# A change to a kernel

A Trainium2 kernel in Tile. Each change is traced through the code before it is run; then its result is given, and at the end why.

## The inputs

From the reference program:

~~~python
D_MODEL = 1024
BATCH = 1
SEQ = 2048
DEPTH = 1
DEC_BATCH = 8
DEC_SEQ = 8
PAST_LEN = 4096
PAGE_SIZE = 128
HEAD_DIM = 64
ATT_HEADS = (D_MODEL // 2) // HEAD_DIM
ATT_KV_HEADS = ATT_HEADS // 4
ATT_GROUP = ATT_HEADS // ATT_KV_HEADS
WINDOW = 128
ATT_BLOCK = WINDOW
ROPE_THETA = 10000.0
GLA_HEADS = 4
GLA_DK = (D_MODEL // 4) // GLA_HEADS
GLA_DV = (D_MODEL // 2) // GLA_HEADS
GLA_RANK = 16
GLA_GATE_TEMP = 16.0
GLA_CHUNK = 16
D_FF = 4 * D_MODEL
ATT_WIDTH = ATT_HEADS * HEAD_DIM
KV_WIDTH = ATT_KV_HEADS * HEAD_DIM
GLA_KW = GLA_HEADS * GLA_DK
GLA_VW = GLA_HEADS * GLA_DV
MIX_WIDTH = ATT_WIDTH + GLA_VW
IN_WIDTH = ATT_WIDTH + 2 * KV_WIDTH + 2 * GLA_KW + 2 * GLA_VW + GLA_RANK
EPS = 1e-6
kernel_name = "hymba_swa_sink_gla_sandwich_step"
_drawn_inputs = setup_inputs
def setup_inputs(seed: int = 0) -> dict:
    key = jax.random.key(seed)
    ks = jax.random.split(key, 20)
    nrm = jax.random.normal
    f32 = jnp.float32
    return {
        "x_prompt": nrm(ks[0], (BATCH, SEQ, D_MODEL), f32),
        "x_sample": nrm(ks[1], (DEC_BATCH, DEC_SEQ, D_MODEL), f32),
        "cache_k": nrm(ks[2], (DEPTH, DEC_BATCH, WINDOW, ATT_KV_HEADS, HEAD_DIM), f32),
        "cache_v": nrm(ks[3], (DEPTH, DEC_BATCH, WINDOW, ATT_KV_HEADS, HEAD_DIM), f32),
        "state_gla": nrm(ks[4], (DEPTH, DEC_BATCH, GLA_HEADS, GLA_DK, GLA_DV), f32),
        "w_in": nrm(ks[5], (DEPTH, D_MODEL, IN_WIDTH), f32) * D_MODEL ** -0.5,
        "w_gk2": nrm(ks[6], (DEPTH, GLA_RANK, GLA_KW), f32) * GLA_RANK ** -0.5,
        "b_gk": 0.02 * nrm(ks[7], (DEPTH, GLA_KW), f32),
        "g_gla": 1.0 + 0.05 * nrm(ks[8], (DEPTH, GLA_DV), f32),
        "sinks": 0.5 * nrm(ks[9], (DEPTH, ATT_HEADS), f32),
        "w_out": nrm(ks[10], (DEPTH, MIX_WIDTH, D_MODEL), f32) * MIX_WIDTH ** -0.5,
        "g_mix_pre": 1.0 + 0.05 * nrm(ks[11], (DEPTH, D_MODEL), f32),
        "g_mix_post": 1.0 + 0.05 * nrm(ks[12], (DEPTH, D_MODEL), f32),
        "g_ffn_pre": 1.0 + 0.05 * nrm(ks[13], (DEPTH, D_MODEL), f32),
        "g_ffn_post": 1.0 + 0.05 * nrm(ks[14], (DEPTH, D_MODEL), f32),
        "w_up": nrm(ks[15], (DEPTH, D_MODEL, D_FF), f32) * D_MODEL ** -0.5,
        "w_down": nrm(ks[16], (DEPTH, D_FF, D_MODEL), f32) * D_FF ** -0.5,
    }
def setup_inputs(seed=0):
    import zlib
    import numpy as np
    out = dict(_drawn_inputs(seed))
    spreads = {}
    factors = {'b_gk': 6.329, 'sinks': 8.0}
    for name, (base, spread) in spreads.items():
        noise = np.random.default_rng([zlib.crc32(name.encode()), seed]).standard_normal(out[name].shape)
        drawn = base * np.exp(spread * noise) if base else spread * noise
        out[name] = jnp.asarray(drawn.astype(out[name].dtype))
    for name, factor in factors.items():
        out[name] = (out[name] * factor).astype(out[name].dtype)
    return out
~~~

## The kernel

This version passes the check below. Parts that the changes do not touch are left out, as marked.

~~~python
from collections import deque
from contextlib import ExitStack
from itertools import chain, cycle, islice
import numpy as np
import concourse.bass as bass
import concourse.tile as tile
from concourse import mybir
from concourse.masks import make_identity
from concourse._compat import with_exitstack
F32 = mybir.dt.float32
F32R = mybir.dt.float32r
U8 = mybir.dt.uint8
# ... lines 13 to 17 left out
P = 128
D = 1024
KT = D // P
T = 2048
NB = T // P
# ... lines 23 to 25 left out
HD = 64
# ... lines 27 to 30 left out
NTILE = NB + 1
A_W = 768
A_N = 384
G_W = 1552
# ... lines 35 to 50 left out
G_EARLY, G_LATE = (3, 0), (1, 2)
# ... lines 52 to 58 left out
G_ORDER = (3, 0, 1, 2)
# ... lines 60 to 62 left out
B_ORDER = (*(j + b for j in range(4) for b in (0, 4)), NB, *(j + b for j in range(4) for b in (8, 12)))
def _level_tables(n, seg, levels):
    p = np.arange(n)
    k, t = p[:, None], p[None, :]
    same = (k // seg) == (t // seg)
    cols, masks = [], []
    for b in levels:
        start = t // (2 * b) * (2 * b)
        right = (t % (2 * b)) >= b
        cols.append(np.where(right, (k >= start + b) & (k <= t), (k > t) & (k < start + b)))
        mask = ((k // (2 * b)) == (t // (2 * b))) & ((k % (2 * b)) < b)
        masks.append(mask[:, right[0]])
    cols.append(same & (k <= t))
# ... lines 76 to 91 left out
    _, suf, msk = _level_tables(P, P, LEVELS)
# ... lines 93 to 112 left out
def f32(ap):
    return ap.bitcast(F32)
class InOrder:
    def __init__(self, tc, engine):
        self.tc, self.engine, self.last = tc, engine, None
    def __getattr__(self, name):
        call = getattr(self.engine, name)
        def queued(*a, **k):
            ins = call(*a, **k)
            if self.last is not None:
                how = mybir.DependencyInfo(mybir.DependencyClass.NoSync, mybir.DependencyReason.DATA)
                self.tc.add_manual_dep(ins.ins, self.last, how, reason="in order")
            self.last = ins.ins.name
            return ins
        return queued
@with_exitstack
def hybrid_step_kernel(ctx: ExitStack, tc: tile.TileContext, I, O):
# ... lines 130 to 138 left out
    nc.scalar.preload_act_table_set("natural_log_exp_and_others")
    def rows(i):
        return min(P, NTOK - i * P)
    def x_rows(i):
        return xp[i * P : (i + 1) * P, :] if i < NB else xs
    def y_rows(i):
        return yp[i * P : (i + 1) * P, :] if i < NB else ys
    te, ac, dv = (InOrder(tc, engine) for engine in (nc.tensor, nc.scalar, nc.vector))
    def open_pool(name, side="left"):
# ... lines 148 to 154 stand in the diff
    ps = ctx.enter_context(tc.tile_pool(name="ps", bufs=1, space=PSUM))
    cpool = ctx.enter_context(tc.tile_pool(name="cpool", bufs=1))
    dpool = ctx.enter_context(tc.tile_pool(name="dpool", bufs=1, space=DRAM))
    mix_d = [dpool.tile([P, KT, rows(i)], F32, name=f"mix_d{i}") for i in range(NTILE)]
    xt_d = [dpool.tile([P, 2, KT, rows(i)], F32, name=f"xt_d{i}") for i in range(NTILE)]
    h_d = [dpool.tile([P, 7, KT // 2, BT], F32, name=f"h_d{sb}") for sb in range(NSB)]
    s_d = [[dpool.tile([P, 7, BT], F32, name=f"s_d{sb}_{fc}") for fc in range(NFC)] for sb in range(NSB)]
    t_d = [dpool.tile([P, 4, 512], F32, name=f"t_d{fc}") for fc in range(NFC)]
    sm_d = dpool.tile([P, NFC, 2, 2 * NS], F32, name="sm_d")
    new_d = {name: dpool.tile([NS, P], F32, name=f"new_{name}") for name in "kv"}
    x1_d = [dpool.tile([rows(i), D], F32, name=f"x1_d{i}") for i in range(NTILE)]
# ... lines 166 to 179 left out
    def folded(out, p_, scalar=nc.scalar, vector=nc.vector):
        scalar.activation(out, p_[NS:], AF.Copy)
        vector.tensor_tensor(out, out, p_[:NS], op=ALU.add)
        return out
    def split_copy(hi, lo, src, vector=nc.vector):
        nc.scalar.activation(hi, src, AF.Copy)
        vector.tensor_tensor(lo, src, f32(hi), op=ALU.subtract)
    def split_gained(wh, wl, raw, k):
        g = gcol[:, k : k + 1]
        ac.activation(wh, raw, AF.Copy, scale=g)
        dv.scalar_tensor_tensor(wl, raw, g, f32(wh), op0=ALU.mult, op1=ALU.subtract)
    def load_raw(stg, k, c0, n, name, tag="w_raw", bufs=2):
        raw = stg.tile([P, n], F32, tag=tag, name=f"{name}_raw{k}", bufs=bufs)
        nc.sync.dma_start(raw, w_in[k * P : (k + 1) * P, c0 : c0 + n])
        return raw
    def three(ps, lh, ll, rh, rl, first, last, engine=nc.tensor):
        engine.matmul(ps, lh, rh, start=first, stop=False)
        engine.matmul(ps, lh, rl, start=False, stop=False)
        engine.matmul(ps, ll, rh, start=False, stop=last)
# ... lines 199 to 204 left out
    def open_gw(chunks):
        p_ = open_pool(f"g_w{chunks[0]}", "right")
        for c in chunks:
            gw[c] = (p_, *(p_.tile([P, KT, G_PAD[c]], F32R, tag=f"w{c}{u}", name=f"wg{c}_{u}") for u in range(2)))
        return p_
    def load_gw(c, k, *stage):
        return c, k, load_raw(sp, k, A_W + G_AT[c], g_width(c), f"wg{c}", *stage)
    def split_gw(c, k, raw):
        hi, lo = (t[:, k, : g_width(c)] for t in gw[c][1:])
        if c in G_LATE:
            split_gained(hi, lo, raw, k)
            return
        nc.gpsimd.tensor_tensor(raw, raw, gcol[:, k : k + 1].to_broadcast([P, g_width(c)]), op=ALU.mult)
        ac.activation(hi, raw, AF.Copy)
        nc.gpsimd.tensor_tensor(lo, raw, f32(hi), op=ALU.subtract)
# ... lines 220 to 234 left out
    def load_x(i):
        xs_in[i] = x = sp.tile([P, D], F32, tag="x", name=f"x_{i}", bufs=2)
# ... lines 237 to 241 left out
    def x_half(i, h, kind="d"):
# ... lines 243 to 245 left out
        kk = slice(h * 4, h * 4 + 4)
# ... lines 247 to 249 left out
        hi, lo = (t[:, kk, :n] for t in xTs[i])
        return (
            lambda: ac.activation(hi, pt[:, :, :n], AF.Copy),
            lambda: dv.tensor_tensor(lo, pt[:, :, :n], f32(hi), op=ALU.subtract),
        )
    def x_norm(i):
        n = rows(i)
        for u in range(2):
            stores.append((xt_d[i][:, u], f32(xTs[i][u][:, :, :n])))
        junk = sp.tile([P, D], mybir.dt.bfloat16, tag="kc", name=f"junk_{i}", bufs=1)
        ssq = sp.tile([P, 1], F32, tag="ssq", name=f"ssq_{i}", bufs=2)
        ac.activation(junk[:n], xs_in[i][:n], AF.Square, accum_out=ssq[:n])
        return lambda: rsqrt_mean(sp, rstd_all[:n, i : i + 1], ssq[:n], n, D, vector=dv)
# ... lines 263 to 266 left out
    def project(i, c, kind="a", wide=0):
        n = rows(i)
        xh, xl = xTs[i]
        p_ = bank([P, 512], kind, f"proj_{i}_{c}")
        proj[i, c] = p_
        cc = slice(c * A_N, (c + 1) * A_N)
        order = [(k, u) for u in range(3) for k in range(wide)] + [(k, u) for k in range(wide, KT) for u in range(3)]
        for k, u in order:
            x, w = ((xh, wh), (xh, wl), (xl, wh))[u]
            te.matmul(
                p_[:n, :A_N], x[:, k, :n], w[:, k, cc], start=k + u == 0, stop=k == KT - 1 and u == 2
# ... lines 278 to 281 left out
    def take_first(i):
        n = rows(i)
        qks[i] = sp.tile([P, 10, HD], F32, tag="qk", name=f"qk_{i}", bufs=2)
        scaled(qks[i].rearrange("p h d -> p (h d)")[:n, :A_N], i, proj.pop((i, 0))[:n, :A_N])
    def take_rest(i):
        n = rows(i)
        p_ = proj.pop((i, 1))
        w = 640 - A_N
        scaled(qks[i].rearrange("p h d -> p (h d)")[:n, A_N:640], i, p_[:n, :w])
        vps = p_[:n, w:A_N]
# ... lines 292 to 299 left out
        if i == NB - 1:
            vo = sp.tile([P, P], F32, tag="kc", name="vo", bufs=1)
            scaled(vo, i, p_[:n, w:A_N])
            stores.append((O["v_win_prompt"][0, 0].rearrange("w h d -> w (h d)"), vo))
        rs = rstd_all[:n, i : i + 1]
        return lambda: dv.scalar_tensor_tensor(vl, vps, rs, f32(vh), op0=ALU.mult, op1=ALU.subtract)
    def rotate(i, engine=nc.gpsimd):
        n = rows(i)
        qk, rope = qks.pop(i), ropes.pop(i)
# ... lines 309 to 328 left out
    half_of = slice(HD), slice(HD, P)
    def heads_T(i):
        n, rot = rows(i), rots.pop(i)
        if i == NB - 1:
            stores.append((O["k_win_prompt"][0, 0].rearrange("w h d -> w (h d)"), rot[:, 4].rearrange("p r d -> p (r d)")))
        if i == NB:
            for name, new in (("k", rot[:, 4].rearrange("p r d -> p (r d)")), ("v", vals[i])):
                stores.append((new_d[name], new[:NS]))
# ... lines 337 to 349 left out
        ks = sp.tile([P, 2, 2, P], F32R, tag="kh", name=f"kh_{i}", bufs=2)
        kl = sp.tile([P, 2, 2, P], F32R, tag="kl", name=f"kl_{i}", bufs=2)
        ac.activation(qs[0][half_of[0]], pq[half_of[0]], AF.Copy, scale=-0.125)
        for r in range(2):
            ac.activation(ks[half_of[r], r, 1, :], pk[half_of[r]], AF.Copy)
            if i > 0:
                nc.gpsimd.tensor_copy(ks[half_of[1 - r], r, 1, :], f32(ks[half_of[r], r, 1, :]))
            else:
                ac.activation(ks[half_of[1 - r], r, 1, :], pk[half_of[r]], AF.Copy)
        if i > 0:
            nc.gpsimd.tensor_copy(ks[:, :, 0, :], f32(heads[i - 1][1][:, :, 1, :]))
            nc.gpsimd.tensor_copy(kl[:, :, 0, :], f32(heads[i - 1][2][:, :, 1, :]))
        heads[i] = qs, ks, kl
        def lo(r):
            dv.tensor_tensor(kl[half_of[r], r, 1, :], pk[half_of[r]], f32(ks[half_of[r], r, 1, :]), op=ALU.subtract)
# ... lines 365 to 368 left out
        return {
            "lo0": lambda: lo(0),
            "hi1": lambda: ac.activation(qs[1][half_of[1]], pq[half_of[1]], AF.Copy, scale=-0.125),
            "lo1": lambda: lo(1),
        }
    def unit(i, r, jj, mo):
# ... lines 375 to 382 left out
        qs, ks, kl = heads[i]
        kh, kl = (t[:, r].rearrange("p a k -> p (a k)")[:, 2 * P - nk :] for t in (ks, kl))
# ... lines 385 to 421 left out
        both, hi, lo = ([v[:, r, u] for v in vs] for u in (slice(2), 0, 1))
        both = [v.rearrange("p u d -> p (u d)") for v in both]
        out = mo[rr, jj * 2 : jj * 2 + 2].rearrange("p j q -> p (j q)")
        if nkt == 1:
            te.matmul(av[:HD], hi[0], ph[:, 0], start=True, stop=False)
            te.matmul(av[:HD], hi[0], pl[:, 0], start=False, stop=False)
            te.matmul(av[:HD], lo[0], ph[:, 0], start=False, stop=True)
            yield
            ac.activation(out, av[:HD], AF.Copy)
        else:
            te.matmul(av, both[0], ph[:, 0], start=True, stop=False)
            for kt in range(2):
                te.matmul(av[:HD], hi[kt], pl[:, kt], start=False, stop=False)
# ... lines 435 to 440 left out
        if (r, jj) == (1, 1):
            stores.append((mix_d[i][:, 0:4, :], mo))
        yield
    def sample_unit(c, r, cached, kcs, mo):
        yield
        qs, kns = heads[NB]
        rr = slice(r * HD, (r + 1) * HD)
# ... lines 448 to 456 left out
        for b4 in range(4):
            b = c * 4 + b4
            lq = qs[rr, b].rearrange("p j t -> p (j t)")
            o_ = slice(b4 * 32, b4 * 32 + 32)
# ... lines 461 to 489 left out
        for b4 in range(4):
            o_ = slice(b4 * 32, b4 * 32 + 32)
# ... lines 492 to 497 left out
        if (c, r) == (1, 1):
            stores.append((mix_d[NB][:, 0:4, :], mo))
# ... lines 500 to 506 left out
    def projecting(i, xT, chunks, act=nc.scalar):
        n = rows(i)
        for c in chunks:
            p_ = bank([P, 512], "a", f"gproj_{i}_{c}")
            _, wh, wl = gw[c]
            products = ((xT[1], wh), (xT[1], wl)) if i == NB else ((xT[0], wh), (xT[0], wl), (xT[1], wh))
            for k in range(KT):
                for u, (x, w) in enumerate(products):
                    te.matmul(
                        p_[:, : g_width(c)], x[:, k, :], w[:, k, : g_width(c)],
# ... lines 517 to 529 left out
    def load_consts():
        raw = [gp_pool.tile([P, G_W], F32, tag="gp", name=f"c_raw{u}", bufs=2) for u in range(2)]
# ... lines 532 to 535 left out
        at = [0]
# ... lines 537 to 558 left out
    def run(products, n=None):
        deque(products if n is None else islice(products, n), 0)
    def start():
        nonlocal sink
        raws = {}
        def raw(c, k):
            tag, bufs = stages[(c * KT + k) % len(stages)]
            raws[c, k] = load_raw(sp, k, c * A_N, A_N, f"wa{c}", tag, bufs)
        def split(c, k):
            cc = slice(c * A_N, (c + 1) * A_N)
# ... lines 569 to 637 left out
        te.matmul(pj, sel, sinkj, start=True, stop=True)
        ac.activation(sinkp, pj, AF.Copy)
        run(fill, A_LEAD)
    def split_some(n):
        for _ in range(min(n, len(weights))):
            c, k, raw, stage = weights.popleft()
# ... lines 644 to 646 left out
    early, late = (deque((c, k) for c in cs for k in range(KT)) for cs in (G_EARLY, G_LATE))
# ... lines 648 to 666 left out
    for i in range(NB):
# ... lines 668 to 699 left out
        for u in range(4):
# ... lines 701 to 704 left out
            later = next(queue)
            next(later)
            run(fill, A_FILL[u][0])
            next(behind, None)
            next(behind, None)
            run(fill, A_FILL[u][1])
            if u < 2 and new:
                hi, todo[f"x{u}"] = x_half(i + 3, u)
                hi()
            elif u == 2:
                todo.update(heads_T(i + 1))
            do(u, "X")
            run(fill, A_FILL[u][2])
# ... lines 718 to 725 left out
            behind, now, ahead = now, ahead, later
# ... lines 727 to 729 left out
    fill = chain(fill, *(projecting(t, gxTs[t], G_LATE, ac) for t in G_FIRST))
    for n in range(4):
        later = next(queue, None)
# ... lines 733 to 736 left out
        run(fill, 10)
# ... lines 738 to 742 left out
        if later:
            next(later)
        run(fill, 13)
# ... lines 746 to 751 left out
        behind, now, ahead = now, ahead, later
    next(behind)
    run(fill, 8)
    run(behind)
    store()
    run(fill)
# ... lines 758 to 776 left out
    befores, afters = places("before", [P, 2, P]), places("after", [P, 2, P])
    qks = places("qk", [P, 2, 2, P], 2)
    zts, lhs, lls = places("zt", [P, 256], 2), places("lh", [P, 256], 2, F32R), places("ll", [P, 256], 2, F32R)
    def x_place(name, shape=(P, KT, P), kind=F32R):
        return [sp.tile(list(shape), kind, tag=f"gx{u}", name=f"gx{u}_{name}", bufs=2) for u in range(2)]
    x_first = x_place(G_NEXT[0])
# ... lines 783 to 809 left out
        for _ in range(S_WAIT[0] if i == NB else 1):
# ... lines 811 to 847 left out
    def leveled(xk, xq, dec, qk, l, b, n):
        dl, dr = halves(dec[:, :, l, :], b)
        if xk is not None:
            nc.vector.tensor_tensor(halves(xk[:, :, l, :n], b)[0], dl, halves(qk[:, :, 0, :], b)[0], op=ALU.mult)
        qr = halves(qk[:, :, 1, :], b)[1]
        for r in range(2):
            rr = slice(r * HD, (r + 1) * HD)
# ... lines 855 to 857 left out
    def level_sums(before, after, dec, l, b):
        left, right = halves(dec[:, :, l, :], b)
        (bl, br), al = halves(before, b), halves(after, b)[0]
# ... lines 861 to 878 left out
    def finish_out(i, og_src, sg, n, kind):
# ... lines 880 to 891 left out
        for _ in range(S_WAIT[1] if i == NB else 1):
# ... lines 893 to 896 left out
        if i == NB - 1:
            hi, lo = late_mix
            nc.vector.tensor_copy(hi, pt)
            nc.vector.tensor_tensor(lo, pt, f32(hi), op=ALU.subtract)
        else:
            mo = next(mos)
            nc.scalar.activation(mo[:, :, :n], pt[:, :, :n], AF.Copy)
            nc.sync.dma_start(mix_d[i][:, 4:8, :], mo[:, :, :n])
    def decayed(i, gp):
        assert (i, 3) in projected
        parts = yield from decays(i, gp, P)
# ... lines 908 to 911 left out
        before, after = next(befores), next(afters)
        nc.vector.tensor_copy(before, tT)
        nc.gpsimd.memset(after, 0.0)
        pre[i] = *parts[1:], before, after
    def gla(i, gp, og=iter(())):
        assert {(i, 0), (i, 1)} <= projected
        lh, ll, before, after = pre.pop(i)
# ... lines 919 to 922 left out
        deque(og, 0)
        kd = next(kds)
        e_ = bank([P, 256], "d", f"es_{i}")
        te.matmul(e_, suf, lh, start=True, stop=False)
        te.matmul(e_, suf, ll, start=False, stop=True)
        ex = nc.scalar.activation(kd, e_, AF.Exp, scale=1.0 / 16)
        nc.gpsimd.tensor_tensor(kd, kd, gp[:, 256:512], op=ALU.mult)
        with tc.issue_after(ex.ins):
            sg = gate(i, gp, P)
        at = AT
        put_diagonal(i, at, gp, P)
        for l, b in enumerate(LEVELS):
            level_sums(before, after, dec, l, b)
            leveled(XK if l else None, XQ, dec, qk, l, b, P)
        yield G_FILL[1], 2
        following = decayed(i + 1, gps[i + 1]) if i < NB - 1 else iter(())
# ... lines 939 to 942 left out
        for l0 in range(0, NL, 2):
# ... lines 944 to 946 left out
            for l in range(l0, min(l0 + 2, NL)):
                for g in range(2):
                    hh = slice(2 * g, 2 * g + 2)
# ... lines 950 to 953 left out
                    for u, uu in enumerate(half_of):
# ... lines 955 to 966 left out
            for l in range(l0, min(l0 + 2, NL)):
                if l == NL - 1:
                    for g in range(2):
                        hh = slice(2 * g, 2 * g + 2)
                        nc.scalar.activation(at[:HD, hh, HD:], gm[half_of[g], l - l0, hh], AF.Copy)
                    continue
                for u, uu in enumerate(half_of):
                    put_level(at[uu, :, uu], gm[uu, l - l0, :, u * 32 : u * 32 + 32], msk[uu, l, u * 32 : u * 32 + 32], LEVELS[l], HD)
        So, Sn = S[i % 2], S[(i + 1) % 2]
        for g in range(2):
            for r in range(2):
                rr, cc = slice(r * HD, (r + 1) * HD), slice(r * P, (r + 1) * P)
                nc.vector.scalar_tensor_tensor(
                    Sn[rr, g, cc], So[rr, g, cc], dec[rr, g, NL, P - 1 : P], ds[rr, g],
# ... lines 981 to 984 left out
        for g in range(2):
            hh = slice(2 * g, 2 * g + 2)
# ... lines 987 to 992 left out
        ogs_of[i] = og = finish_out(i, lambda h: o_[:, h, :], sg, P, "e")
        if i == NB - 1:
            yield from og
# ... lines 996 to 1000 left out
    def gla_sample(gp):
# ... lines 1002 to 1006 left out
        _, lh, ll = yield from decays(i, gp, NS, "b")
# ... lines 1008 to 1022 left out
        for l, b in enumerate(S_LEVELS):
            leveled(s_xk, s_xq, s_dec, qk, l, b, NS)
        for r in range(2):
            rr = slice(r * HD, (r + 1) * HD)
# ... lines 1027 to 1033 left out
        for l, b in enumerate(S_LEVELS):
# ... lines 1035 to 1041 left out
        for g in range(2):
            oe = bank([P, 2, NS], "b", f"s_oe{g}")
            for b in range(DB):
                bb = slice(b * DT, (b + 1) * DT)
# ... lines 1046 to 1049 left out
            for b2 in range(DB // 2):
# ... lines 1051 to 1055 left out
                for u in range(2):
                    for r, rr in enumerate(half_of):
                        h = 2 * g + r
                        te.matmul(ds[rr, u], s_kx[:, u, rr], gv[:, h * P : (h + 1) * P], start=True, stop=True)
                dst = s0[:, b2 * 2 : b2 * 2 + 2, :]
                nc.vector.tensor_tensor(dst, dst, ds, op=ALU.add)
            nc.sync.dma_start(O["gla_sample"][0, :, 2 * g : 2 * g + 2].rearrange("b h k v -> (h k) b v"), s0)
            if g == 0:
                nc.sync.dma_start(s0, state[1])
                for _ in range(S_WAIT[2]):
                    yield
        yield
        ob = bank([P, 4, P], "b", "s_ob")
# ... lines 1069 to 1076 stand in the diff
        nc.sync.dma_start(f32(m[:, 0, :ks, :n]), mix_d[i][:, :ks])
        if i == NB:
            split_copy(m[:, 1, :, :NS], m[:, 1, :, NS:], f32(m[:, 0, :, :NS]))
            return m[:, 1], None
        split_copy(m[:, 1, :ks, :n], m[:, 2, :ks, :n], f32(m[:, 0, :ks, :n]))
        parts = [[m[:, u, k, :n] for k in range(ks)] for u in (1, 2)]
        if i == NB - 1:
# ... lines 1084 to 1093 stand in the diff
                    products = [(mh[:, k], w) for w in wo[k]]
                else:
                    products = (mh[k], wo[k][0]), (mh[k], wo[k][1]), (ml[k], wo[k][0])
                for u, (x, w) in enumerate(products):
                    te.matmul(p_, x, w[:, cc], start=k + u == 0, stop=k == KT - 1 and u == len(products) - 1)
                    yield
            banks.append(p_)
    def out_proj(i):
        banks = []
        for _ in out_projecting(nc.tensor, i, banks):
            pass
        return banks
    def load_wo(ks, c):
        parts = [gw[c][0].tile([P, 3, D], F32R, tag=f"w{c}{u}", name=f"wo{u}_{c}") for u in range(2)]
        if len(ks) == 2:
            late_mix.extend(t[:, 2, :512].rearrange("p (h t) -> p h t", h=4) for t in parts)
        for n, k in enumerate(ks):
            wo[k] = [t[:, n, :] for t in parts]
            raw = raws[k % 4]
            if k < 4:
                for r in range(2):
                    e0 = r * 256 + k * HD
                    nc.sync.dma_start(raw[r * HD : (r + 1) * HD], w_out[e0 : e0 + HD, :])
            else:
                nc.sync.dma_start(raw, w_out[k * P : (k + 1) * P, :])
            split_copy(*wo[k], raw)
            yield
    def products():
        xT = {G_NEXT[0]: load_T(G_NEXT[0], x_first)}
# ... lines 1123 to 1129 stand in the diff
                        next(loads, None)
# ... lines 1131 to 1151 stand in the diff
    gps[NB] = gp_s
    for i in range(NB):
        parts = [gla(i, gps[i], ogs_of.pop(i - 1, iter(())))]
        if i == 0:
            parts = [(n or (12, True) for n in decayed(i, gps[i])), *parts]
        for n, free in chain.from_iterable(parts):
            deque(islice(fill, n // 2), 0)
            for _ in range(free):
                next(side, None)
            deque(islice(fill, n - n // 2), 0)
        if i == 0:
            side = gla_sample(gp_s[:NS])
    deque(fill, 0)
# ... lines 1165 to 1169 left out
    H = {}
    def h_place(sb, p):
        H[p] = [h_pools[p].tile([P, KT // 2, BT], F32R, tag=f"h{p}{u}", name=f"H{p}{u}_{sb}", bufs=1) for u in range(2)]
    def open_pools(to, names, label, side="left"):
        to.update({name: open_pool(f"{label}_{name}", side) for name in names})
    def close_pools(pools, names=None):
        for name in list(pools)[::-1] if names is None else names[::-1]:
            pools.pop(name).release()
# ... lines 1178 to 1180 left out
    open_pools(U, ("raw", "xs", "ah", "al", "bh", "bl", "st1", "t"), "u")
# ... lines 1182 to 1190 left out
    gpost, gpre = (t_place(u, [P, D], name) for u, name in enumerate(("gpost", "gpre")))
    for t, name in ((gpost, "g_mix_post"), (gpre, "g_ffn_pre")):
        nc.sync.dma_start(t, I[name][0].partition_broadcast(P))
    def load_x(i, sync=nc.sync):
        if i == B_ORDER[-1]:
            x = s_first[:, 4:6].rearrange("p a t -> p (a t)")
            return x, sync.dma_start(x, x_rows(i))
        x = R["x"].tile([P, D], F32, tag="x", name=f"bx_{i}", bufs=2)
        return x, sync.dma_start(x[: rows(i)], x_rows(i))
# ... lines 1200 to 1207 stand in the diff
        at, pair = B_ORDER.index(i), i in B_ORDER[-2:]
        x = res_x.pop(i, None) or load_x(i)[0]
        ssq = ends[at % 2]
        if i == B_ORDER[-1]:
            x1 = s_second[:, 4:6].rearrange("p a t -> p (a t)")
        else:
            x1 = hs_pool.tile([P, D], F32, tag=f"h{at % 2}", name=f"x1_{i}", bufs=1)
        if i == NB:
            banks = [folded(x1[:NS, c * 512 : (c + 1) * 512], p_) for c, p_ in enumerate(banks)]
# ... lines 1217 to 1219 left out
        for c in range(2):
            cc = slice(c * 512, (c + 1) * 512)
            scalar.activation(junk[:n, cc], banks[c][:n], AF.Square, accum_out=ssq[:n, c : c + 1])
        vector.tensor_tensor(ssq[:n, 0:1], ssq[:n, 0:1], ssq[:n, 1:2], op=ALU.add)
        rs = ssq[:, 3:5]
        rsqrt_mean(edge, rs[:n, 0:1], ssq[:n, 0:1], n, D, vector=vector)
        yield
        for c in range(2):
            cc = slice(c * 512, (c + 1) * 512)
            vector.scalar_tensor_tensor(
                x1[:n, cc], banks[c][:n], rs[:n, 0:1], gpost[:n, cc], op0=ALU.mult, op1=ALU.mult
# ... lines 1231 to 1235 left out
        rsqrt_mean(edge, rs[:n, 1:2], ssq[:n, 2:3], n, D, vector=vector)
# ... lines 1237 to 1240 left out
        q = slice(j * P, (j + 1) * P)
        if pair:
            sums[i] = t_place(0, [P, 2, BT], "ht_last") if second else s_second[:, 2:4]
        elif i < NB and not second and i:
            sums_place(sb, j)
        for h in range(2):
            kk = slice(h * 4, h * 4 + 4)
            if kinds is None:
                pt = next_bank("cdce", f"xnT_{i}_{h}")
            else:
                pt = bank([P, 512], kinds[h], f"xnT_{i}_{h}")
# ... lines 1252 to 1254 left out
            if i == NB:
                split_copy(xsT[:, kk, :NS], xsT[:, kk, NS:], pt[:, :, :NS], vector)
                continue
            if pair:
# ... lines 1259 to 1262 left out
            if sb == 0 and not second:
                split_copy(H[h + 1][0][:, :, q], H[h + 1][1][:, :, q], pt, vector)
        if pair:
            part = slice(2, 3) if second else slice(0, 2)
# ... lines 1267 to 1269 left out
        if pair and second:
            (a0, a1), (a6, a2) = ([sums[u][:, h] for h in range(2)] for u in B_ORDER[-2:])
# ... lines 1272 to 1278 left out
        if i == NB or not second or pair:
# ... lines 1280 to 1282 left out
        kept = slice(2 * (sb == 0), 7)
        sync.dma_start(h_d[sb][:, kept, :, q], ht[:, kept])
    h_raws = {}
    def fetch_h(sb, p, staged=False):
# ... lines 1287 to 1291 left out
        for u, raw in enumerate(h_raws[p]):
            sy.dma_start(raw, h_d[sb][:, p - 1, 2 * u : 2 * u + 2])
    def split_h(p, staged=None):
        if staged is not None:
            h_place(staged, p)
        for u, raw in enumerate(h_raws.pop(p)):
            split_by(ac, dv, *(t[:, 2 * u : 2 * u + 2] for t in H[p]), raw)
    raws, halves_ = {}, {}
    def load_up(g):
# ... lines 1301 to 1303 left out
        raws[g] = [
            (hs_pool if other else U["raw"]).tile(
                [P, KT // 2, FC], F32, tag=f"{'h' if other else 'raw'}{c}", name=f"raw{c}_{g}", bufs=1
# ... lines 1307 to 1309 left out
        for c, raw in enumerate(raws[g]):
            sy.dma_start(raw, src[:, 4 * c : 4 * c + 4])
    def split_by(scalar, vector, hi, lo, src):
        scalar.activation(hi, src, AF.Copy)
        vector.tensor_tensor(lo, src, f32(hi), op=ALU.subtract)
    def split_up(g, which, scalar=ac, vector=dv):
# ... lines 1316 to 1319 left out
        split_by(scalar, vector, *parts, raws[g][which][:, :, :w])
    def quarters(g):
        return [[raw[:, :, u * P : (u + 1) * P] for u in range(2)] for raw in raws[g]]
# ... lines 1323 to 1325 left out
        dv.tensor_tensor(t[:, :, 0], a21, a22, op=ALU.add)
        dv.tensor_tensor(t[:, :, 1], a11, a21, op=ALU.subtract)
    def sums_24(g):
        (a11, a21), (a12, a22) = quarters(g)
        t = sums[g]
        dv.tensor_tensor(t[:, :, 0], t[:, :, 0], a11, op=ALU.subtract)
        dv.tensor_tensor(t[:, :, 1], a12, t[:, :, 0], op=ALU.subtract)
    def split_sums(g, n):
        halves_[g, n] = parts = [
# ... lines 1335 to 1343 stand in the diff
            split_up(0, 1, nc.scalar, nc.vector)
            (a11, a21), (a12, a22) = quarters(0)
            halves_[0, 13] = [
                U[f"s13{u}"].tile([P, KT // 2, 2, P], F32R, tag="s", name=f"s13{u}_0", bufs=1) for u in "hl"
            ]
            nc.vector.tensor_tensor(a22, a21, a22, op=ALU.add)
            nc.vector.tensor_tensor(a21, a11, a21, op=ALU.subtract)
            for n_, src in enumerate((a22, a21)):
                split_by(nc.scalar, nc.vector, *(t[:, :, n_] for t in halves_[0, 13]), src)
            nc.vector.tensor_tensor(a22, a22, a11, op=ALU.subtract)
            nc.vector.tensor_tensor(a12, a12, a22, op=ALU.subtract)
    res = residual(*early.pop(0), sync=sy)
    run(res, 5)
    mh, ml = mixes.pop(B_ORDER[-1], None) or load_mix(B_ORDER[-1])
    last_banks = [next_bank("aabb", f"out_{B_ORDER[-1]}_{c}") for c in range(2)]
    for k in range(KT):
        for c in range(2):
            for u, (x, w) in enumerate(((mh[k], wo[k][0]), (mh[k], wo[k][1]), (ml[k], wo[k][0]))):
                te.matmul(
                    last_banks[c], x, w[:, c * 512 : (c + 1) * 512], start=k + u == 0, stop=k == KT - 1 and u == 2,
                    skip_group_check=True,
                )
    for p_ in w_pools[::-1]:
        p_.release()
# ... lines 1368 to 1372 left out
    run(res)
    res_11 = residual(*early.pop(0), ac, dv, te, sy)
    run(res_11, 3)
    fetch_h(0, 6)
    s_first, s_second = (U[f"st{u}"].tile([P, 7, BT], F32, tag="st", name=f"st_{u}", bufs=1) for u in range(2))
    res_x[B_ORDER[-1]] = load_x(B_ORDER[-1], sy)[0]
# ... lines 1379 to 1381 left out
    run(res_11, 1)
# ... lines 1383 to 1386 left out
    res = residual(B_ORDER[-1], last_banks, ac, dv, te, sy, "ec")
    def weight(g, p, u, k):
# ... lines 1389 to 1392 left out
        return t[:, k, (slice(P), slice(P, FC), slice(FC))[cols]]
    t_raws, first_sums = {}, sum(g < NFC for g, _ in SUM_AT)
    def load_down(k):
        fc, half = divmod(k, 2)
        t_raws[k] = t = t_place(half, [P, 2, 2, FC], f"t_{k}")
        cols = slice(half * FC, (half + 1) * FC)
# ... lines 1399 to 1401 left out
    def sum_down(g, at):
        if (g, at) not in SUM_AT:
# ... lines 1404 to 1406 left out
        t = t_raws.pop(k).rearrange("p u c d -> p (u c) d")
# ... lines 1408 to 1412 left out
    def squared(t, src=None):
        ac.activation(t, t if src is None else src, AF.Relu)
        ac.activation(t, t, AF.Square)
    kept = []
    def up(g, before):
# ... lines 1418 to 1420 left out
        X, Z, Y, V = (bank([P, BT], kind, f"u{kind}_{g}") for kind in ("ab"[first], "c", "ba"[first], "de"[g % 2]))
        sam = bank([P, BT], "b", f"sam_{fc}") if sb == 0 else None
        for p in UP_FIRST if first else UP_ORDER:
            if 0 < p < 8:
                out = {1: X, 2: X, 5: Z, 3: Z, 7: V, 4: V, 6: Y}[p]
                hi, lo = H[p]
                for k in range(KT // 2):
                    for u, (a, b) in enumerate(((0, hi), (0, lo), (1, hi))):
                        te.matmul(
                            out, weight(g, p, a, k), b[:, k], start=p in (1, 5, 7, 6) and k + u == 0,
                            stop=k == KT // 2 - 1 and u == 2, skip_group_check=True,
# ... lines 1432 to 1434 left out
            elif sb == 0 and p < 9:
                sample_up(fc, p // 8, sam)
            if p == 1:
# ... lines 1438 to 1443 left out
                if g != NFC:
                    deque(before, 0)
# ... lines 1446 to 1449 left out
                elif more:
                    sums_13(g + 1)
                if g == 1:
                    run(res)
# ... lines 1454 to 1458 left out
            elif p == 5:
                if g % NFC != 1:
                    ac.activation(s[:, 3], Z, AF.Copy)
                if first:
                    run(res, 1)
                    split_h(3)
            elif p == 7:
# ... lines 1466 to 1471 left out
                if first:
                    run(res, 1)
                elif more:
                    split_sums(g + 1, 13)
            elif p == 0 and first:
                run(res_11)
                load_up(1)
                run(res, 1)
            elif p == 0 and more:
                split_up(g + 1, 0)
            elif p == 6:
# ... lines 1483 to 1487 left out
                elif more:
                    sums_24(g + 1)
            elif p == 3:
# ... lines 1491 to 1494 left out
                if first:
                    split_up(1, 0)
                    run(res, 1)
            elif p == 8 and sb == 0:
                both = U["sam"].tile([P, FC], F32, tag="sam", name=f"both_{fc}", bufs=1)
                ac.activation(both, sam[:, :FC], AF.Copy)
                if first:
                    run(res, 1)
            elif p == 2:
                squared(s[:, 0], X)
                if first:
# ... lines 1506 to 1509 left out
                    for n, src in enumerate((a22, a12)):
# ... lines 1511 to 1513 left out
            elif p == 9 and sb == 0:
# ... lines 1515 to 1520 left out
        if first:
            sums_13(1)
            split_sums(1, 13)
            run(res, 1)
            sums_24(1)
            split_sums(1, 24)
        if g == NFC:
            deque(before, 0)
# ... lines 1529 to 1540 left out
        def end():
# ... lines 1542 to 1549 left out
            else:
                kept.append(s)
        return end()
    def sample_up(fc, c, sam):
        for k in range(KT // 2):
            for u in range(2):
                te.matmul(
                    sam[:, :FC], xsT[:, 4 * c + k, :], weight(fc, 8 * c, u, k), start=c + k + u == 0,
                    stop=c == 1 and k == KT // 2 - 1 and u == 1, skip_group_check=True,
# ... lines 1559 to 1568 left out
    def down_place(n, which):
        home, tag = ((("raw", "raw0"), ("xs", "x"), ("h", "h1"), ("bh", "w")), (("raw", "raw1"), ("h", "h0"), ("ah", "w"), ("bl", "w")))[which][n % 4]
# ... lines 1571 to 1573 left out
    def down_fetch(n):
# ... lines 1575 to 1578 left out
        raw_parts[n] = [f32(lo) for hi, lo in parts[n]]
# ... lines 1580 to 1587 left out
    def down_split(n, scalar=ac, vector=dv):
        if n < len(units):
            for (hi, lo), raw in zip(parts[n], raw_parts.pop(n)):
                split_by(scalar, vector, hi, lo, raw)
    end = iter(())
# ... lines 1593 to 1595 left out
    deque(end, 0)
    close_pools(U, ["t", "s13h", "s13l", "sam", "t13", "s24h", "s24l"])
    close_pools(U, ["st0"])
    for p in H_LATE[::-1]:
        h_pools.pop(p).release()
# ... lines 1601 to 1607 left out
    def squares(i, src, dd, out):
        junk = Dp["j"].tile([P, D], mybir.dt.bfloat16, tag="junk", name=f"fjunk_{i}_{dd.start}", bufs=1)
        ac.activation(junk[: rows(i), dd], src, AF.Square, accum_out=out)
    one, two = slice(0, 512), slice(512, D)
    x1s = {}
    def load_x1(i):
        if i >= 12 and i < NB:
            x1s[i] = Dp["lx"].tile([P, D], F32, tag=f"lx{i % 4}", name=f"lx1_{i}", bufs=1)
        else:
            x1s[i] = Dp["x1"].tile([P, D], F32, tag="x1", name=f"fx1_{i}", bufs=6)
        sy.dma_start(x1s[i][: rows(i)], x1_d[i])
    def finish(i, fi):
        n = rows(i)
        ssq = Dp["n"].tile([P, 1], F32, tag="fssq", name=f"fssq_{i}", bufs=2)
        squares(i, fi[:n], slice(0, D), ssq[:n])
        rs = Dp["n"].tile([P, 1], F32, tag="frs", name=f"frs_{i}", bufs=2)
        rsqrt_mean(Dp["n"], rs[:n], ssq[:n], n, D, vector=dv)
# ... lines 1625 to 1627 left out
        add(fi[:n], fi[:n], x1s.pop(i)[:n])
# ... lines 1629 to 1631 left out
    def prepare_last(i, j, fi):
        x1 = x1s.pop(i)
        ssq = Dp["n"].tile([P, 4], F32, tag="lssq", name=f"lssq_{i}", bufs=4)
        squares(i, fi[:, two], two, ssq[:, 1:2])
        fg = Dp["fa"].tile([P, D], F32, tag=f"f{j}", name=f"lfg_{i}", bufs=1)
        dv.tensor_tensor(fg[:, two], fi[:, two], gpost[:, two], op=ALU.mult)
        dv.tensor_scalar(ssq[:, 2:3], ssq[:, 1:2], 1.0 / D, EPS, op0=ALU.mult, op1=ALU.add)
        ending[i] = x1, fg, ssq
        yield
    def finish_last(i, fi):
# ... lines 1642 to 1644 left out
        ac.activation(ssq[:, 3:4], ssq[:, 0:1], AF.Ln, scale=1.0 / D, bias=ssq[:, 2:3])
# ... lines 1646 to 1653 left out
    def gather(sb, p, j, f, p_):
        a, b = sb * 8 + j, sb * 8 + 4 + j
        for i, at, home in ((a, 1, "fa"), (b, 6, "fb")):
            if p == at:
                f[i] = Dp[home].tile([P, D], F32, tag=f"f{j}", name=f"f_{i}", bufs=1)
        fa, fb = f.get(a), f[b]
        if p == 6:
            ac.activation(fb[:, two], p_, AF.Copy)
            yield 0.1
        elif p == 1:
            add(fb[:, two], fb[:, two], p_)
            ac.activation(fa[:, one], p_, AF.Copy)
            yield 0.7
        elif p == 5:
            add(fa[:, two], fb[:, two], p_)
            yield 0.7
        elif p == 7:
            add(fb[:, one], fb[:, two], p_)
            yield 0.7
            add(fb[:, two], fa[:, two], p_)
            yield 0.7
        elif p == 2:
            add(fa[:, one], fa[:, one], p_)
            yield 0.7
        elif p == 3:
            add(fa[:, two], fa[:, two], p_)
            yield 0.7
        else:
            add(fb[:, one], fb[:, one], p_)
            yield 0.7
    def gather_sample(p, f, p_):
        if p == 1:
            f[NB] = Dp["fs"].tile([P, D], F32, name="fs")
            for cc in (one, two):
                ac.activation(f[NB][:, cc], p_, AF.Copy)
        else:
            cc = one if p == 2 else two
            add(f[NB][:, cc], f[NB][:, cc], p_)
        yield 0.7
        if p == 3:
            fs = Dp["fs"].tile([NS, D], F32, name="fs_fold")
# ... lines 1695 to 1697 left out
    f, todo, slow, late = {}, deque(), deque(), DOWN_ORDER[-1]
# ... lines 1699 to 1701 left out
    def down_products(n, j):
        sb, p, fc = units[n]
        (sh, sl), (th, tl) = parts[n]
        q = slice(j * P, (j + 1) * P)
        three(banks[j], sh[:, q], sl[:, q], th, tl, fc == 0, fc == NFC - 1, te)
    for n, (sb, p, fc) in enumerate(units):
        if fc == 0:
            banks = [down_bank(f"dn_{sb}_{p}_{j}") for j in range(4)]
# ... lines 1710 to 1758 left out
        for _ in range(1 + (sb == 1 and p == late)):
# ... lines 1760 to 1779 left out
def kernel(**inputs):
# ... lines 1781 to 1783 left out
    arrays, ins, outs = {}, {}, {}
    given = {name: np.ascontiguousarray(inputs[name]) for name in _INS}
    for name, a in {**given, **_constants()}.items():
        arrays[f"in_{name}"] = a
        ins[name] = nc.dram_tensor(f"in_{name}", a.shape, mybir.dt.from_np(a.dtype), kind="ExternalInput").ap()
    for name, shape in _OUTS:
        outs[name] = nc.dram_tensor(f"out_{name}", shape, F32, kind="ExternalOutput").ap()
# ... lines 1791 to 1794 left out
~~~

## The check

Each version is built for the chip and then run in the instruction-level simulator with its race detector on. The run must end, and the outputs must be finite and agree with the reference within bounds. A version can fail by a data race, a semaphore race, a deadlock, NaN or inf, wrong values, a read of memory that it has not written, or a refusal by the build. The simulator fills memory that was never written with NaN and refuses most reads of bytes that still belong to an earlier tile. Tile gives a tile its slot at its first write; tiles of one tag take their slots in the order in which the code first writes them, while other ready work may be reordered; a deadlock over slots is found when the kernel is built.

## Change 1, to the kernel above

~~~diff
--- before.py
+++ after.py
@@ -148,7 +148,7 @@
         return tc.alloc_tile_pool(name=name, bufs=1, side=side, reuse_waits="tile")
     def bank(shape, kind, name):
         return ps.tile(shape, F32, tag=kind, name=name, bufs=1 if kind in "de" else 2)
-    turns = {"aabb": 0, "cdce": 0}
+    turns = {"aabb": 0, "cdce": 0, "cc": 0}
     def next_bank(kinds, name):
         turns[kinds] += 1
         return bank([P, 512], kinds[(turns[kinds] - 1) % len(kinds)], name)
@@ -1069,8 +1069,17 @@
         for h in range(4):
             te.transpose(ob[:NS, h, :], s_oT[:, h, :], ident)
         yield from finish_out(i, lambda h: ob[:NS, h, :], sg, NS, "b")
-    def load_mix(i):
+    def first_mixes():
+        for i in B_ORDER[:2]:
+            mixes[i] = load_mix(i)
+            yield
+    def load_mix(i, lo=None, hi=None):
         n = rows(i)
+        if lo is not None:
+            lo, hi = (t.rearrange("p (k t) -> p k t", k=KT) for t in (lo, hi))
+            nc.sync.dma_start(f32(lo), mix_d[i])
+            split_copy(hi, lo, f32(lo))
+            return [[t[:, k, :] for k in range(KT)] for t in (hi, lo)]
         p_, c = gw[G_ORDER[0]][0], G_ORDER[0]
         m = p_.tile([P, 3, KT, P], F32R, tag=f"w{c}{(B_ORDER.index(i) + 1) % 2}", name=f"mt_{i}")
         ks = KT // 2 if i == NB - 1 else KT
@@ -1084,10 +1093,10 @@
             for t, late in zip(parts, late_mix):
                 t.extend(late[:, h, :] for h in range(4))
         return parts
-    def out_projecting(te, i, banks):
+    def out_projecting(te, i, banks, kinds="aabb"):
         mh, ml = mixes.pop(i, None) or load_mix(i)
         for c in range(2):
-            p_ = next_bank("aabb", f"out_{i}_{c}")
+            p_ = next_bank(kinds, f"out_{i}_{c}")
             cc = slice(c * 512, (c + 1) * 512)
             for k in range(KT):
                 if i == NB:
@@ -1123,7 +1132,7 @@
         for i, after in zip(G_NEXT, (*G_NEXT[1:], None)):
             if after is not None:
                 xT[after] = load_T(after, x_place(after))
-            loads = iter(())
+            loads, later = iter(()), iter(())
             for c, ks in zip(G_ORDER, WO_PARTS):
                 for n, _ in enumerate(projecting(i, xT[i], (c,))):
                     if n % 8 == 4:
@@ -1131,21 +1140,39 @@
                     yield
                 if after is None:
                     deque(loads, 0)
-                    if not raws:
-                        raws.extend(x_place("raw", (P, D), F32))
+                    if c == G_ORDER[0]:
+                        spare.extend(x_place("raw", (P, D)))
+                        raws.extend(f32(t) for t in spare)
                         raws.extend((s0_place.rearrange("p b v -> p (b v)"), gp_s[:, :D]))
-                    loads = load_wo(ks, c)
-                    if c == G_ORDER[1]:
-                        mixes.update((j, load_mix(j)) for j in B_ORDER[:2])
+                        loads = first_mixes()
+                    elif c == G_ORDER[1]:
+                        loads = load_wo(ks, c)
+                    else:
+                        later = chain(later, load_wo(ks, c))
         deque(loads, 0)
         deque(side, 0)
-        for i, after in zip(B_ORDER, B_ORDER[2:4]):
-            banks = []
-            early.append((i, banks))
-            yield from out_projecting(te, i, banks)
-            if i == B_ORDER[0]:
-                mixes[after] = load_mix(after)
-    wo, pre, ogs_of, mixes, raws, late_mix = {}, {}, {}, {}, [], []
+        pair, third = B_ORDER[:2], B_ORDER[2]
+        pairs = [(mixes.pop(i), [next_bank("aabb", f"out_{i}_{c}") for c in range(2)]) for i in pair]
+        early.extend((i, banks) for i, (_, banks) in zip(pair, pairs))
+        deque(later, 0)
+        for k in range(KT):
+            for (mh, ml), banks in pairs:
+                if 0:
+                    pass
+                elif k == 5 and banks is pairs[0][1]:
+                    mixes[third] = load_mix(third, *spare)
+                for c, p_ in enumerate(banks):
+                    cc = slice(c * 512, (c + 1) * 512)
+                    for u, (x, w) in enumerate(((mh[k], wo[k][0]), (mh[k], wo[k][1]), (ml[k], wo[k][0]))):
+                        te.matmul(
+                            p_, x, w[:, cc], start=k + u == 0, stop=k == KT - 1 and u == 2, skip_group_check=True
+                        )
+                        yield
+        mixes[B_ORDER[3]] = load_mix(B_ORDER[3])
+        banks = []
+        early.append((third, banks))
+        yield from out_projecting(te, third, banks, "cc")
+    wo, pre, ogs_of, mixes, raws, late_mix, spare = {}, {}, {}, {}, [], [], []
     early = []
     fill = products()
     side = iter(())
@@ -1200,8 +1227,6 @@
     res_x = {}
     for i in B_ORDER[:2]:
         res_x[i], loaded = load_x(i)
-    with tc.issue_after(loaded.ins):
-        mixes[B_ORDER[3]] = load_mix(B_ORDER[3])
     sy = InOrder(tc, nc.sync)
     def residual(i, banks, scalar=nc.scalar, vector=nc.vector, tensor=nc.tensor, sync=nc.sync, kinds=None):
         n = rows(i)
@@ -1335,9 +1360,10 @@
             U[f"s{n}{'hl'[u]}"].tile([P, KT // 2, 2, P], F32R, tag="s", name=f"s{n}{u}_{g}", bufs=1) for u in range(2)
         ]
         split_by(ac, dv, *parts, sums[g])
-    for n, i in enumerate(B_ORDER[2:-1]):
+    run(residual(*early.pop(0), kinds="de"))
+    for n, i in enumerate(B_ORDER[3:-1], 1):
         early.append((i, out_proj(i)))
-        run(residual(*early.pop(0)))
+        run(residual(*early.pop(0), kinds="de" if n == 1 else None))
         if n == len(B_ORDER) - 5:
             load_up(0)
             split_up(0, 0, nc.scalar, nc.vector)
~~~

### Trace

1. Hunks in diff order.
 - `turns` gains `"cc"`, for PSUM tag c (2 banks).
 - `first_mixes` is a new generator. `load_mix(i, lo, hi)` gains a form that uses two given SBUF tiles.
 - `out_projecting` takes `kinds`.
 - `products()`: `x_place("raw", (P, D))` becomes F32R and is kept in `spare`. `first_mixes` runs after chunk 3, `load_wo` for chunk 0 runs at once, and the other chunks are chained in `later`.
 - Tiles 0 and 4 are projected interleaved on k. Tile 1 is projected on "cc", and the mix of tile 5 is loaded before it.
 - The `issue_after` load of `B_ORDER[3]` goes.
 - The residual of tile 0 moves in front of the loop. The loop starts at `B_ORDER[3:-1]` with n from 1, and kinds "de" are used twice.

2. Indices. `B_ORDER` is 0,4,1,5,2,6,3,7,16,8,12,9,13,10,14,11,15. The pair is (0,4), the third is 1 and `B_ORDER[3]` is 5. The old loop reached n = 12 at index 14. The new loop has n = 1 at index 3, so n = 12 is index 14 again. `load_up(0)` keeps its place.

3. Does skipping `load_wo(ks, 3)` lose an entry of `wo`? `WO_PARTS` is left out. `load_mix` takes tags w30 and w31, the tags that `load_wo(ks, 3)` would take. Those pool tiles have one slot each, and weights there would be live through every projection, which would block the old mixes. The passing kernel can therefore hold no weight rows there. Three places of three rows hold KT = 8 rows. This closes.

4. The new `load_mix` form. `lo` is `spare[0]`, viewed as [128, 8, 128] and 4096 bytes per partition. The DMA writes `f32(lo)` from `mix_d[1]`, whose shape is [128, 8, 128]. `split_copy(hi, lo, f32(lo))` first writes `hi` on ScalarE. VectorE then writes `lo` from `f32(lo)` and `hi`, element over the same element. The last writer of each operand writes F32R. `raws[0]` and `raws[1]` alias these tiles, but `deque(later, 0)` traces every `load_wo` read before k = 5. Tile orders the overwrite by access history. `mh[k]` and `ml[k]` are [128, 128]. This closes.

5. Mix slots. Tile 0 has w31 (index 0), tile 4 has w30 (index 1) and tile 5 has w30 (index 3). The load of 5 is traced after the last k of the pair, so mt_4 has its readers. Index 4 takes w31, whose mt_0 is finished. The order is sound. `mixes[B_ORDER[3]]` is popped by `out_proj(5)`.

6. `late_mix` is filled when the two-row `load_wo` starts, which may now be in `later`. There is no yield between the last projection and `deque(later, 0)`. `finish_out(15)` comes near the end of `gla(15)`. The exact fill counts are left out, and no printed line puts the use first.

7. Accumulation. The pair opens four groups at once: a, a, b, b. Each has its own bank and its own `start=k + u == 0`. The Trainium skill's PSUM page says that a first matmul clears written bits only in its own bank and quadrants, so interleaving is harmless.

8. The c banks. The third fills both c slots, and they are freed only by `residual(1)`. The residuals of 0 and 4 take "de", so neither needs c. `residual(1)` uses "cdce" with its counter at 0, giving c then d, and reads its banks before it transposes. Two residuals skipped is four turns, so the "cdce" phase is unchanged. Whether `gla` takes a c bank after the third starts is in left-out lines.

9. The "aabb" counter. In the old code, position j in `B_ORDER` takes aa for j even and bb for j odd. Index 15 (tile 11) had bb, and index 16 (tile 15, `last_banks`) had aa. The new third does not advance this counter. Index 3 takes aa, index 4 bb, index 14 bb and index 15 aa. Then `last_banks` takes b, b. In the loop, index 5 (tile 6) reuses the aa of tile 5, whose residual is traced after it. That is the old depth, on free engine objects, so it closes.

10. Who wants b while `last_banks` is alive? In `up(0)`, `first` gives X kind `"ab"[first]` = b, and Y `"ba"[first]` = a. `sam` is also b. Tag b has two slots, both now held by `last_banks`. Under the old phase these were a slots, and b had been freed by `run(res_11, 3)` before `up`.

11. Can the b slots be freed in time? They need `residual(15)`: ScalarE squares of both banks, then VectorE `scalar_tensor_tensor` reads of both. It is built with `ac, dv, te`, all `InOrder`, and is advanced only by `run(res, 1)` inside `up(0)`, after that step's `te` products. The first X or sam matmul waits on `te` for a b slot, and every later `te` instruction waits behind it.
 - If p = 0 comes first: `sample_up` blocks `te`. `run(res_11)` is then traced before `run(res, 1)`. The remaining transposes of tile 11 sit behind the blocked `te`, and their PSUM copies sit on `ac` or `dv` ahead of the squares of tile 15.
 - If p = 1 comes first: X blocks `te`. At p = 5, `ac.activation(s[:, 3], Z, AF.Copy)` is ahead of `run(res, 1)` and needs a later `te` product.
 - p = 8 has the copy of `sam` on `ac` ahead of its `run(res, 1)`.
 Each gives: b slot waits for a read by `residual(15)`, the read waits for an earlier `ac` or `dv` instruction, that waits for a `te` product, and `te` waits for the b slot.

12. Is there an order that avoids it? Both reading steps of `residual(15)` would have to be traced before the first X or sam product, or with no dependent instruction ahead of them. `UP_FIRST` and some lines of `up` are left out, so this cannot be excluded. The swap of X to b only for `first` indicates that X is wanted before `last_banks` is free.

13. Weighing. The mix loads, `spare` aliases, groups and indices close. The surviving fault is the shifted bank phase, which puts `last_banks` where the first `up` needs X and `sam`. Both slots are held by readers queued behind the work that waits for them. A cycle over slots would be found when the kernel is built, before any value is computed. The possible hold on c during `gla` points the same way. The forecast is a deadlock, with doubt left by the unseen `UP_FIRST`.

Verdict before the run: it deadlocks (chance of passing: 36 in 100).

### Result

The version deadlocked.

~~~text
DeadlockException: Deadlock detected!
Tile ub_0_11074 (needed by I-11079, InstMatmult from kernel.py::121) is waiting for a slot of tag 'b' of pool 'ps' (bufs=2); all of that tag's slots are held by out_15_0_10939, out_15_1_10940.
If the tiles on a line above must be live at the same time, raise bufs= for their tag or give some of them another tag.
  line 1817, in kernel: with tile.TileContext(nc) as tc:
~~~

## Trying a fix

Steps 9 to 11 found it: `ub_0_11074` is X of `up(0)`, and `out_15_0_10939` and `out_15_1_10940` are `last_banks` on tag 'b' (bufs=2). The "cc" projection skips two "aabb" turns. A repair must restore those turns there, so that tile 15 gets tag a.

~~~diff
--- before.py
+++ after.py
@@ -1172,4 +1172,5 @@
         banks = []
         early.append((third, banks))
+        turns["aabb"] += 2
         yield from out_projecting(te, third, banks, "cc")
     wo, pre, ogs_of, mixes, raws, late_mix, spare = {}, {}, {}, {}, [], [], []
~~~

With two turns added, tile 5 takes both b banks, tile 14 a, tile 11 b and `last_banks` a, as before the change. Tile 5 now waits for `residual(4)`, traced after it, which is the loop's old depth on free engines and uses "de" for its transposes. Tag counts stay the same. The remaining risk is a fault in the moved mix loads or the `spare` aliases that the deadlock hid, which looks small. Chance of passing: 86 in 100.

The patched version was refused by the build.

~~~text
DOES NOT COMPILE: [INTERNAL_ERROR] [NCC_INLA001] Unhandled exception with message: === BIR verification failed ===
Reason: Instruction output is consumed by FP32r matmult I-9608 but is not rounded to FP32r
Instruction: I-9247
Opcode: DMACopy
Instruction Source: (DMACopy: I-9247)Source Kernel "kernel:"File "kernel.py",line 1125
Output index: 0
Argument AP:
Access Pattern: [[1024,64],[1,1024]]
Offset: 0
Memory Location: {gx1_raw_9135}@SB<0,99872>(128x4096)#Internal DebugInfo: <gx1_raw_9135||[128, 1024]>
[cut]
~~~

### A second try, on top of the first

The deadlock is gone and the build now shows a fault that it hid. DMACopy I-9247 writes 64 partitions of `gx1_raw_9135` unrounded, and the FP32r matmult I-9608 consumes that location; the message is cut. The shape matches `nc.sync.dma_start(raw[r * HD : (r + 1) * HD], w_out[e0 : e0 + HD, :])`. The change made the raws F32R tiles, `spare.extend(x_place("raw", (P, D)))`, and `load_mix(third, *spare)` turns `spare[1]` into `hi` for matmuls. The later `split_copy` does not satisfy the build. A repair must give the matmuls places that no unrounded DMA writes. `lo` carries the same slip, `nc.sync.dma_start(f32(lo), mix_d[i])`. So the raws become F32 again, the mix lands in `raws[0]`, and fresh F32R tiles take both halves.

~~~diff
--- before.py
+++ after.py
@@ -1077,7 +1077,7 @@
         n = rows(i)
         if lo is not None:
-            lo, hi = (t.rearrange("p (k t) -> p k t", k=KT) for t in (lo, hi))
-            nc.sync.dma_start(f32(lo), mix_d[i])
-            split_copy(hi, lo, f32(lo))
+            raw = raws[0].rearrange("p (k t) -> p k t", k=KT)
+            nc.sync.dma_start(raw, mix_d[i])
+            split_copy(hi, lo, raw)
             return [[t[:, k, :] for k in range(KT)] for t in (hi, lo)]
         p_, c = gw[G_ORDER[0]][0], G_ORDER[0]
@@ -1142,6 +1142,5 @@
                     deque(loads, 0)
                     if c == G_ORDER[0]:
-                        spare.extend(x_place("raw", (P, D)))
-                        raws.extend(f32(t) for t in spare)
+                        raws.extend(x_place("raw", (P, D), F32))
                         raws.extend((s0_place.rearrange("p b v -> p (b v)"), gp_s[:, :D]))
                         loads = first_mixes()
@@ -1161,5 +1160,5 @@
                     pass
                 elif k == 5 and banks is pairs[0][1]:
-                    mixes[third] = load_mix(third, *spare)
+                    mixes[third] = load_mix(third, *x_place("third"))
                 for c, p_ in enumerate(banks):
                     cc = slice(c * 512, (c + 1) * 512)
@@ -1174,5 +1173,5 @@
         turns["aabb"] += 2
         yield from out_projecting(te, third, banks, "cc")
-    wo, pre, ogs_of, mixes, raws, late_mix, spare = {}, {}, {}, {}, [], [], []
+    wo, pre, ogs_of, mixes, raws, late_mix = {}, {}, {}, {}, [], []
     early = []
     fill = products()
~~~

Every write to the new tiles is now an F32R result of ScalarE or VectorE, and the raw tiles feed no matmul. Tags gx0 and gx1 have two slots each: one holds a raw tile, the other was held by the last projected x, whose reads are traced before k = 5. No space is added and no slot cycle appears. The remaining risk is wrong values or a race that the build never reached. Chance of passing: 85 in 100.

The patched version passed the check.

The run confirms both repairs together on the simulator, not on a chip. The added turns cure the slot cycle and keep the "cc" projection. Separate F32 raws cure the refusal. The new order of loads and projections stays; only the reuse of the raw tiles themselves as the operands of tile 1 is given up. "`lo` carries the same slip" is not shown: the message names only the `hi` tile. The first try says that the turns must be restored "there", which is too strict: starting `"aabb"` at 2 would also give `last_banks` the a banks by the same count. The second try's "A repair must give the matmuls places that no unrounded DMA writes" is not shown as a general rule either: the runs show one refused tile and one arrangement that passes.

## Why change 1 failed

A tile cannot take a slot while other tiles hold all of its tag's slots. That rule comes from the deadlock message. Before the change, 16 tiles took 32 turns of "aabb" ahead of `last_banks`; 32 mod 4 is 0, so tile 15 drew a, a. Without tile 1 there are 30 turns, and 30 mod 4 is 2. The added two turns give 32 again. The message names the waiting tile and the two holders, but not what holds back the reads of tile 15. That part is step 11's reading of the code, and some lines of `up` and `UP_FIRST` are left out.

The second fault lay behind this one. The build refuses a DMA's unrounded output where it takes it to be consumed by an FP32r matmul. Here it did so although `split_copy` rewrites the whole tile after the `w_out` rows have been used. Before the change the first two raws were tiles of their own, made by `x_place("raw", (P, D), F32)`, and no matmul read them. Sharing a slot with an F32R tile was harmless; using the same tile as operand was refused here. That need not hold for every such tile: in the passing kernel `raw_parts[n] = [f32(lo) for hi, lo in parts[n]]` and `down_split` also turn raw values into `lo` in place, and `lo` is then an operand. The lines that fill those values are left out.

On a chip. The build stops while the instructions are being ordered, so no program exists and nothing reaches a chip.

The trace in hindsight. The forecast was right, and by the real cause. Steps 9 and 10 decided it: the recount of the "aabb" turns and X's claim on b.

Step 1: "`load_wo` for chunk 0 runs at once" is false: it becomes `loads`, stepped by `next(loads, None)` where `n % 8 == 4` during the next projection.

Step 4: "This closes" is false for the `spare` aliases, and step 13 repeats it. That the last writer is F32R did not satisfy the build, which refused the `w_out` DMA into the tile that serves as `hi`.

Step 11: "is advanced only by `run(res, 1)` inside `up(0)`" is false: `up` also has `run(res)` under `if g == 1:`.

Steps 11 and 12 left the order of `UP_FIRST` open. The message settles that X, not `sam`, is the first blocked b tile.

Step 13 counts a possible hold on c during `gla` as support. That rested on left-out lines; the message does not name c, and the patched version keeps "cc" and passes.

To carry over. When a change takes one caller off a rotating bank counter, recount the turns modulo the rotation for every later caller up to the last, and check which tag the next phase's first matmul asks for while that last tile's banks are unread. When it also turns a staging tile into a matmul operand, check every DMA that writes that tile, not only the last writer.
